# A change to a kernel

A Trainium2 kernel in Tile. Each change is traced through the code before it is run; then its result is given, and at the end why.

## The inputs

From the reference program:

~~~python
D_MODEL = 1024
BATCH = 1
SEQ = 1024
DEPTH = 1
MEM_LEN = 256
SSM_GROUP = 16
SSM_WIDTH = 768
SSM_GROUPS = SSM_WIDTH // SSM_GROUP
SSM_STATE = 64
SSM_DT_MIN = 0.001
SSM_DT_MAX = 0.1
ATT_HEAD_DIM = 64
ATT_HEADS_PER_GROUP = 4
DILATION_PATTERN = ((128, 1), (512, 4), (2048, 16))
ATT_GROUPS = len(DILATION_PATTERN)
ATT_HEADS = ATT_GROUPS * ATT_HEADS_PER_GROUP
ATT_WIDTH = ATT_HEADS * ATT_HEAD_DIM
ATT_MERGED = ATT_HEADS_PER_GROUP * ATT_HEAD_DIM
ATT_SCALE = ATT_HEAD_DIM ** -0.5
ROT_DIM = ATT_HEAD_DIM // 4
ROPE_THETA = 500000.0
XATT_HEADS = 4
XATT_HEAD_DIM = D_MODEL // XATT_HEADS
XATT_SCALE = XATT_HEAD_DIM ** -0.5
D_FF = 4 * D_MODEL
DEEPNORM_ALPHA = (2 * DEPTH) ** 0.25
DEEPNORM_BETA = (8 * DEPTH) ** -0.25
LN_EPS = 1e-5
NEG_INF = -1e30
OFF_U = 0
OFF_Q = OFF_U + SSM_WIDTH
OFF_K = OFF_Q + ATT_WIDTH
OFF_V = OFF_K + ATT_WIDTH
OFF_GS = OFF_V + ATT_WIDTH
OFF_GA = OFF_GS + D_MODEL
IN_COLS = OFF_GA + D_MODEL
~~~

The reference program's inputs, by name, type and shape:

~~~text
x: float32 [1, 1024, 1024]
mem: float32 [1, 256, 1024]
positions: int32 [1, 1024]
ln_in_g: float32 [1024]
ln_in_b: float32 [1024]
w_in: float32 [1, 1024, 5120]
b_in: float32 [1, 5120]
ssm_log_dt: float32 [1, 48]
ssm_a_re: float32 [1, 48, 64]
ssm_a_im: float32 [1, 48, 64]
ssm_b_re: float32 [1, 48, 64, 16]
ssm_b_im: float32 [1, 48, 64, 16]
ssm_c_re: float32 [1, 48, 16, 64]
ssm_c_im: float32 [1, 48, 16, 64]
ssm_d: float32 [1, 768]
w_glu: float32 [1, 768, 2048]
b_glu: float32 [1, 2048]
w_att_up: float32 [1, 256, 1024]
w_mix_out: float32 [1, 1024, 1024]
b_mix_out: float32 [1, 1024]
ln1_g: float32 [1, 1024]
ln1_b: float32 [1, 1024]
w_xq: float32 [1, 1024, 1024]
w_xkv: float32 [1, 1024, 2048]
w_xo: float32 [1, 1024, 1024]
ln2_g: float32 [1, 1024]
ln2_b: float32 [1, 1024]
w_ff1: float32 [1, 1024, 4096]
b_ff1: float32 [1, 4096]
w_ff2: float32 [1, 4096, 1024]
b_ff2: float32 [1, 1024]
ln3_g: float32 [1, 1024]
ln3_b: float32 [1, 1024]
~~~

## The kernel

This version passes the check below. Parts that the changes do not touch are left out, as marked.

~~~python
from collections import deque
from contextlib import ExitStack
import numpy as np
import concourse.bass as bass
import concourse.tile as tile
from concourse import mybir
from concourse._compat import with_exitstack
FT = mybir.dt.float32
FR = mybir.dt.float32r
I32 = mybir.dt.int32
AF = mybir.ActivationFunctionType
OP = mybir.AluOpType
AX = mybir.AxisListType
PSUM = bass.MemoryType.PSUM
DRAM = bass.MemoryType.DRAM
SEQ = 1024
D = 1024
NT = SEQ // 128
KB = D // 128
MEM = 256
G = 48
ALPHA = 2.0 ** 0.25
ATT_SCALE = 0.125
XATT_SCALE = 0.0625
LN_EPS = 1e-5
NWH = 6
NRAW = 3
MAGIC = 12582912.0
def _split_bits(v, bits, n):
    parts = []
    rest = float(v)
    for _ in range(n - 1):
        e = int(np.floor(np.log2(abs(rest))))
        q = 2.0 ** (e - bits + 1)
        p = float(np.round(rest / q) * q)
        parts.append(p)
        rest -= p
    parts.append(float(np.float32(rest)))
    return parts
HALF_PI = _split_bits(np.pi / 2, 8, 4)
LN2 = _split_bits(np.log(2.0), 12, 3)
INV_FREQ = [float(np.float32(v)) for v in (
    np.float32(500000.0) ** (-np.arange(0, 16, 2, dtype=np.float32) / np.float32(16)))]
@with_exitstack
def block_kernel(ctx, tc, I, out, dbg=None):
    nc = tc.nc
    dbg = dbg or {}
    act, dve, pool, pe, sp = nc.scalar, nc.vector, nc.gpsimd, nc.tensor, nc.sync
    ctx.enter_context(tc.manual_schedule())
    def open_pool(name, side, **kw):
        p = tc.tile_pool(name=name, bufs=1, side=side, **kw)
        return p, p.__enter__()
    def close_pool(p):
        p.__exit__(None, None, None)
    con_c, con = open_pool("con", "left")
    win_c, win = open_pool("win", "left")
    act_c, actp = open_pool("actp", "left")
    ps_c, ps = open_pool("ps", "left", space=PSUM)
    dr_c, dr = open_pool("dr", None, space=DRAM)
    cst = con.tile([128, 514], FT, name="cst")
    ident = cst[:, 0:128]
# ... lines 62 to 65 left out
    cols = con.tile([128, 70], FT, name="cols")
    dcol = con.tile([128, G], FT, name="dcol")
    hbg = con.tile([128, 16], FT, name="hbg")
    hbz = con.tile([128, 8], FT, name="hbz")
    COL_U, COL_G, COL_GLU, COL_F1 = 0, 6, 22, 38
    def mmbank(shape=(128, 512)):
        return ps.tile(list(shape), FT, name="mm", tag="mm", bufs=4)
    def axbank(shape):
        return ps.tile(list(shape), FT, name="ax", tag="ax", bufs=4)
    def mm3(o, lh, ll, rh, rl, first, last):
        pe.matmul(o, lhsT=lh, rhs=rh, start=first, stop=False)
        pe.matmul(o, lhsT=lh, rhs=rl, start=False, stop=False)
        pe.matmul(o, lhsT=ll, rhs=rh, start=False, stop=last)
    class Stream:
        def __init__(self):
            self.req = []
            self.nd = self.ns = self.nu = 0
            self.raw = {}
            self.sp = {}
        def add(self, ap, n):
            self.req.append((ap, n))
        def pump(self, limit=10 ** 9):
            while True:
                moved = False
                while self.nd < min(len(self.req), limit) and self.nd - self.ns < NRAW:
                    ap, n = self.req[self.nd]
                    t = win.tile([128, 1024], FT, name="wraw", tag="wraw", bufs=NRAW)
                    sp.dma_start(t[:, :n], ap)
                    self.raw[self.nd] = t
                    self.nd += 1
                if self.ns < self.nd and self.ns - self.nu < NWH:
                    n = self.req[self.ns][1]
                    r = self.raw.pop(self.ns)
                    h = win.tile([128, 1024], FR, name="whi", tag="whi", bufs=NWH)
                    l = win.tile([128, 1024], FR, name="wlo", tag="wlo", bufs=NWH)
                    act.copy(h[:, :n], r[:, :n])
                    dve.tensor_sub(l[:, :n], r[:, :n], h[:, :n].bitcast(FT))
                    self.sp[self.ns] = (h, l)
                    self.ns += 1
                    moved = True
                if not moved:
                    return
        def get(self, ahead=0):
            i = self.nu + ahead
            if i not in self.sp:
                self.pump()
            return self.sp[i]
        def done(self):
            self.sp.pop(self.nu)
            self.nu += 1
    W = Stream()
    a_dr = dr.tile([8, 128, 2, 512], FT, name="a_dr")
    b_dr = dr.tile([8, 128, 2, 512], FT, name="b_dr")
    u_dr = dr.tile([128, G, 128], FT, name="u_dr")
    y_dr = dr.tile([128, G, 128], FT, name="y_dr")
    h_dr = dr.tile([NT, 128, D], FT, name="h_dr")
    at_dr = dr.tile([3, SEQ, 264], FT, name="at_dr")
    g_dr = dr.tile([16, 128, SEQ], FT, name="g_dr")
    for nm, n in (("wxk", 8), ("wxv", 8), ("wu", 6), ("wxqT", 8), ("wxo", 8)):
        for i in range(n):
            W.add(I[nm][i], 1024)
    for g in range(3):
        for i in range(4):
# ... lines 129 to 143 left out
    for hc in range(8):
        for i in range(4):
            W.add(I["wff1"][4 * hc + i], 1024)
        for i in range(4):
            W.add(I["wff2"][4 * hc + i], 1024)
    stp = con
    def rstd_of(mv):
        w = stp.tile([128, 4], FT, name="rs", tag="rs", bufs=3)
        v, a, y, t = (w[:, i:i + 1] for i in range(4))
        dve.tensor_scalar(v, mv[:, 1:2], LN_EPS, None, op0=OP.add)
        dve.tensor_scalar(a.bitcast(I32), v.bitcast(I32), 1, None, op0=OP.arith_shift_right)
        dve.tensor_scalar(y.bitcast(I32), a.bitcast(I32), -1.0, float(0x5F3759DF), op0=OP.mult, op1=OP.add)
        for _ in range(3):
            dve.scalar_tensor_tensor(t, y, v, y, op0=OP.mult, op1=OP.mult)
            dve.tensor_scalar(t, t, -0.5, 1.5, op0=OP.mult, op1=OP.add)
            dve.tensor_mul(y, y, t)
        dve.scalar_tensor_tensor(t, mv[:, 0:1], -1.0, y, op0=OP.mult, op1=OP.mult)
        return y, t
    def layer_norm(x, g, b, geng=pool):
        st = stp.tile([128, 2, 6], FT, name="bst", tag="bst", bufs=3)
        mv = stp.tile([128, 2], FT, name="bmv", tag="bmv", bufs=3)
        dve.bn_stats(st[:, 0, :], x[:, 0:512])
        dve.bn_stats(st[:, 1, :], x[:, 512:1024])
        dve.bn_aggr(mv, st)
        r, nm = rstd_of(mv)
        act.activation(x, x, AF.Identity, bias=nm, scale=r)
        geng.tensor_mul(x, x, g)
        pool.tensor_add(x, x, b)
    def split_ps(hi, lo, p):
        act.copy(hi, p)
        dve.tensor_sub(lo, p, hi.bitcast(FT))
    def transpose_in(x, ah, al, t, kb0=0, nk=KB):
        for b in range(nk // 4):
            p = axbank((128, 4, 128))
            for k in range(4):
                pe.transpose(p[:, k, :], x[:, (4 * b + k) * 128:(4 * b + k + 1) * 128], ident)
            sl = (slice(None), slice(kb0 + 4 * b, kb0 + 4 * b + 4), slice(t * 128, t * 128 + 128))
            split_ps(ah[sl], al[sl], p)
    sides = []
    later = []
    def defer(n, f):
        later.append([n, f])
    def slot(tick=True):
        W.pump()
        for q in later:
            q[0] -= 1
        for q in [q for q in later if q[0] < 0]:
            later.remove(q)
            q[1]()
        if tick:
            for g in list(sides):
                if next(g, "end") == "end":
                    sides.remove(g)
    kv_c, kvp = open_pool("kv", "left")
    st_c, stl = open_pool("start", "right")
    mh = stl.tile([128, KB, MEM], FR, name="mh")
    ml = stl.tile([128, KB, MEM], FR, name="ml")
    hh = actp.tile([128, KB, SEQ], FR, name="acth", tag="acth")
    hl = actp.tile([128, KB, SEQ], FR, name="actl", tag="actl")
    xt = {}
    def load_x(t):
        xt[t] = stl.tile([128, D], FT, name="xt", tag="xt", bufs=3)
        sp.dma_start(xt[t], I["x"][t])
    xm = []
    for half in range(2):
        s = slice(4 * half, 4 * half + 4)
        xm.append(stl.tile([128, 4, MEM], FT, name="xt", tag="xt", bufs=3))
        sp.dma_start(xm[half], I["memT"][:, s])
        if half == 0:
            W.pump(1)
    for half in range(2):
        s = slice(4 * half, 4 * half + 4)
        act.copy(mh[:, s], xm[half])
        dve.tensor_sub(ml[:, s], xm[half], mh[:, s].bitcast(FT))
    W.pump(2)
    load_x(0)
    lng = stl.tile([128, D], FT, name="lng")
    lnb = stl.tile([128, D], FT, name="lnb")
    sp.dma_start(cst, I["cst"])
    W.pump(3)
    sp.dma_start(lng, I["ln_in_g"].to_broadcast([128, D]))
    sp.dma_start(lnb, I["ln_in_b"].to_broadcast([128, D]))
    W.pump(4)
    load_x(1)
    load_x(2)
    sp.dma_start(cols, I["cols"])
    sp.dma_start(dcol, I["dcol"])
    def ln_in(t):
        layer_norm(xt[t], lng, lnb)
    def ln_out(t):
        x = xt.pop(t)
        transpose_in(x, hh, hl, t)
        sp.dma_start(h_dr[t], x)
        if t + 3 < NT:
            load_x(t + 3)
    T = {}
    def make_tables(tab):
        T["rope_c"] = tab.tile([128, 24, 8], FT, name="rope_c")
        T["rope_s"] = tab.tile([128, 24, 8], FT, name="rope_s")
        T["PrR"] = tab.tile([128, G, 8], FT, name="PrR")
        T["PiR"] = tab.tile([128, G, 8], FT, name="PiR")
        T["Pr"] = tab.tile([128, G, 9], FT, name="Pr")
        T["Pi"] = tab.tile([128, G, 9], FT, name="Pi")
        T["Ebc"] = tab.tile([128, G, 16], FT, name="Ebc")
        T["Ebs"] = tab.tile([128, G, 16], FT, name="Ebs")
        T["Eac"] = tab.tile([128, G, 8], FT, name="Eac")
        T["Eas"] = tab.tile([128, G, 8], FT, name="Eas")
        T["r8"] = tab.tile([128, G], FT, name="r8")
        T["fr"] = tab.tile([128, G], FT, name="fr")
        T["fi"] = tab.tile([128, G], FT, name="fi")
        T["sfr"] = tab.tile([128, G], FT, name="sfr")
        T["sfi"] = tab.tile([128, G], FT, name="sfi")
    def ts(o, i, s1, op0, s2=None, op1=None, e=dve):
        if op1 is None:
            e.tensor_scalar(o, i, s1, None, op0=op0)
        else:
            e.tensor_scalar(o, i, s1, s2, op0=op0, op1=op1)
    def stt(o, a, s, b, op0, op1):
        dve.scalar_tensor_tensor(o, a, s, b, op0=op0, op1=op1)
    def pts(o, i, s1, op0, s2=None, op1=None, e=pool):
        ts(o, i, s1, op0, s2, op1, e)
    def mac(e, o, a, s, b, tmp):
        if e is dve:
            stt(o, a, s, b, OP.mult, OP.add)
        else:
            pts(tmp, a, s, OP.mult)
            pool.tensor_add(o, tmp, b)
    def exp_acc(e, o, x, w):
        a, k, r, p, t = w
        pts(a, x, 174.0, OP.min, -174.0, OP.max, e=e)
        pts(k, a, float(1.0 / np.log(2.0)), OP.mult, MAGIC, OP.add, e=e)
        pts(k, k, MAGIC, OP.subtract, e=e)
        mac(e, r, k, -LN2[0], a, t)
# ... lines 277 to 287 left out
        pts(p, p, 1.0, OP.add, e=e)
        yield
        pts(r, k, 0.5, OP.mult, MAGIC, OP.add, e=e)
        pts(r, r, MAGIC, OP.subtract, e=e)
        e.tensor_sub(k, k, r)
        for q in (r, k):
            pts(q, q, 127.0, OP.add, 8388608.0, OP.mult, e=e)
            e.tensor_copy(a.bitcast(I32), q)
            e.tensor_mul(p, p, a)
        e.tensor_copy(o, p)
    def sincos(e, so, co, x, w):
        k, r, q, t, h = w
        pts(k, x, float(2.0 / np.pi), OP.mult, MAGIC, OP.add, e=e)
        pts(k, k, MAGIC, OP.subtract, e=e)
        mac(e, r, k, -HALF_PI[0], x, t)
# ... lines 303 to 306 left out
        pts(t, t, MAGIC, OP.add, e=e)
        pts(t, t, MAGIC, OP.subtract, e=e)
        mac(e, k, t, -4.0, k, q)
        pts(h, k, 0.5, OP.mult, -0.25, OP.add, e=e)
        pts(h, h, MAGIC, OP.add, e=e)
        pts(h, h, MAGIC, OP.subtract, e=e)
# ... lines 313 to 328 left out
        pts(co, t, 1.0, OP.add, e=e)
# ... lines 330 to 340 left out
    def params(pp):
        bc = lambda a, n: a.rearrange("p (g o) -> p g o", o=1).to_broadcast([128, G, n])
        v = lambda a: a.rearrange("p a b -> p (a b)")
        posi = pp.tile([128, 24], I32, name="posi")
        sp.dma_start(posi, I["pos"])
        posf = pp.tile([128, 24], FT, name="posf")
        ab = pp.tile([128, 3, G], FT, name="ab")
        sp.dma_start(ab, I["ssm_a"])
        ang = pp.tile([128, 24, 8], FT, name="ang")
        w = [pp.tile([128, 8 * G], FT, name=f"scr{i}") for i in range(5)]
        wr = [pp.tile([128, 192], FT, name=f"wr{i}") for i in range(5)]
        rden = pp.tile([128, G], FT, name="rden")
        dw = pp.tile([128, G], FT, name="dw")
# ... lines 354 to 360 left out
        for _ in sincos(pool, v(T["rope_s"]), v(T["rope_c"]), v(ang), wr):
            pass
        yield
        dt = pp.tile([128, G], FT, name="dt")
        are, aim = ab[:, 1, :], ab[:, 2, :]
        yield from exp_acc(dve, dt, ab[:, 0, :], [t[:, :G] for t in w])
        mg = pp.tile([128, 2, G], FT, name="mg")
# ... lines 368 to 372 left out
        th = pp.tile([128, 8, G], FT, name="th")
        sn = pp.tile([128, 8, G], FT, name="sn")
        cn = pp.tile([128, 8, G], FT, name="cn")
# ... lines 376 to 398 left out
        n = 1
        while n < 8:
            m = min(n, 8 - n)
            a = [w[i][:, :G * m].rearrange("p (g o) -> p g o", o=m) for i in range(4)]
            br_, bi_ = (q[:, :, n:n + 1].to_broadcast([128, G, m]) for q in (T["Pr"], T["Pi"]))
            pool.tensor_mul(a[0], T["Pr"][:, :, 1:m + 1], br_)
            pool.tensor_mul(a[1], T["Pi"][:, :, 1:m + 1], bi_)
# ... lines 406 to 429 left out
    def mem_proj(nm, step):
        h_ = kvp.tile([128, 8, MEM], FR, name=nm + "h")
        l_ = kvp.tile([128, 8, MEM], FR, name=nm + "l")
        for i in range(8):
            wh, wl = W.get()
            wh, wl = (t.rearrange("p (k c) -> p k c", k=KB) for t in (wh, wl))
            p = mmbank()
            for k in range(KB):
                mm3(p[:, :MEM], wh[:, k, :], wl[:, k, :], mh[:, k, :], ml[:, k, :], k == 0, k == KB - 1)
            split_ps(h_[:, i, :], l_[:, i, :], p[:, :MEM])
            W.done()
            step(i)
            slot()
        return h_, l_
    def lnstep(base):
        def f(i):
            i += base
            if i % 3 == 0:
                ln_in(i // 3)
            elif i % 3 == 2 and i >= 5:
                ln_out((i - 5) // 3)
        return f
    kh_, kl_ = mem_proj("kh", lnstep(0))
    vh_, vl_ = mem_proj("vh", lnstep(8))
    for half in range(2):
        if half:
            close_pool(st_c)
            tab_c, tab = open_pool("tab", "right")
            make_tables(tab)
            par_c, parp = open_pool("par", "right")
            sides.append(params(parp))
        for b in range(6):
            wh, wl = W.get(0 if half else b)
            wh, wl = (t.rearrange("p (k c) -> p k c", k=KB) for t in (wh, wl))
            us = kvp.tile([128, 8, 64], FT, name="us", tag="us", bufs=2)
            p = mmbank()
            s = slice(512 * half, 512 * half + 512)
            for k in range(KB):
                mm3(p, wh[:, k, :], wl[:, k, :], hh[:, k, s], hl[:, k, s], k == 0, k == KB - 1)
            act.activation(us, p.rearrange("p (c j) -> p j c", j=8), AF.Identity,
                           bias=cols[:, COL_U + b:COL_U + b + 1], scale=1.0)
            if half:
                W.done()
            else:
                for t in {0: (4,), 1: (5,), 3: (6,), 5: (7,)}.get(b, ()):
                    ln_out(t)
                for t in {0: (6,), 2: (7,)}.get(b, ()):
                    ln_in(t)
            for g8 in range(8):
                sp.dma_start(u_dr.rearrange("(j ci) g c -> ci j g c", j=8)[:, :, 8 * b + g8, 64 * half:64 * half + 64],
                             us[16 * g8:16 * g8 + 16])
            slot()
    def abst():
        return kvp.tile([128, 512], FT, name="abst", tag="us", bufs=2)
    for cb in range(8):
        wh, wl = W.get()
        wh, wl = (t.rearrange("p (k c) -> p k c", k=KB) for t in (wh, wl))
        for ch in range(2):
# ... lines 488 to 494 left out
            ab = abst()
            act.copy(ab, p)
            sp.dma_start(a_dr[4 * ch + cb // 2, :, cb % 2, :], ab)
        W.done()
        slot()
    for c in range(2):
        for h in range(4):
            wh, wl = W.get()
            wh, wl = (t.rearrange("p (k c) -> p k c", k=2) for t in (wh, wl))
            for kh in range(2):
                p = mmbank()
                for k in range(2):
                    s = (slice(None), 2 * h + k, slice(kh * 128, kh * 128 + 128))
                    mm3(p, vh_[s], vl_[s], wh[:, k, :], wl[:, k, :], k == 0, k == 1)
                ab = abst()
                act.copy(ab, p)
                sp.dma_start(b_dr[4 * c + h, :, kh, :], ab)
            W.done()
            slot()
    while sides:
        slot()
    ts(hbg, cols[:, COL_G:COL_G + 16], 0.5, OP.mult)
    ts(hbz, cols[:, COL_GLU + 8:COL_GLU + 16], 0.5, OP.mult)
# ... lines 518 to 520 left out
    xe = ssm.tile([128, 4, 9, 16], FT, name="xe")
    cmx = [ssm.tile([128, 4, 10, 16], FT, name=f"cmx{i}") for i in range(2)]
    dts = ssm.tile([128, 4, 128], FT, name="dts")
    pool.memset(xe, 0.0)
    pool.memset(dts, 0.0)
    for t in cmx:
        pool.memset(t, 0.0)
    tt = lambda o, a, b, op: pool.tensor_tensor(o, a, b, op=op)
    def ssm_tables(b, d):
        gs = slice(4 * b, 4 * b + 4)
        raw = ssm.tile([128, 4, 4, 16], FT, name="sraw", tag="sraw", bufs=1)
        sp.dma_start(raw, I["ssm_bc"][b])
        U = ssm.tile([128, 4, 128], FT, name="U", tag="U", bufs=2)
        sp.dma_start(U, u_dr[:, gs, :])
        d["U"] = U
        f16 = lambda a: a[:, gs].rearrange("p (g o) -> p g o", o=1).to_broadcast([128, 4, 16])
        w = ssm.tile([128, 4, 4, 16], FT, name="sw", tag="sw", bufs=1)
        big = ssm.tile([128, 640], FT, name="sbig", tag="sbig", bufs=1)
# ... lines 539 to 549 left out
        bm = ssm.tile([128, 4, 8, 16], FT, name="bm", tag="bm", bufs=1)
# ... lines 551 to 568 left out
        ec = ssm.tile([128, 4, 8, 16], FT, name="ec", tag="ec", bufs=1)
        es = ssm.tile([128, 4, 8, 16], FT, name="es", tag="es", bufs=1)
# ... lines 571 to 580 left out
    def ssm_pe1(d):
# ... lines 582 to 584 left out
        bt = ssm.tile([128, 4, 128], FT, name="bt", tag="bt", bufs=1)
# ... lines 586 to 596 left out
    def ssm_pe2(b, d):
# ... lines 598 to 600 left out
        vd = ssm.tile([128, 4, 128], FT, name="vd", tag="vd", bufs=1)
        t2 = ssm.tile([128, 4, 128], FT, name="t2", tag="t2", bufs=1)
# ... lines 603 to 607 left out
        gt = ssm.tile([128, 4, 128], FT, name="gt", tag="gt", bufs=1)
# ... lines 609 to 611 left out
        t3 = ssm.tile([128, 4, 128], FT, name="t3", tag="t2", bufs=1)
# ... lines 613 to 617 left out
    def ssm_pe3(b, d):
        p = axbank((128, 4, 128))
        yo = ssm.tile([128, 4, 128], FT, name="yo", tag="vd", bufs=1)
        for g in range(4):
            pe.matmul(p[:, g, :], lhsT=dts[:, g, :], rhs=d["U"][:, g, :], start=True, stop=False)
            pe.matmul(p[:, g, 1:128], lhsT=d["cm"][:, g, 2:10, :].rearrange("p j o -> p (j o)"),
                      rhs=d["H"][:, g, 0:127], start=False, stop=True)
        for g in range(4):
            stt(yo[:, g, :], d["U"][:, g, :], dcol[:, 4 * b + g:4 * b + g + 1], p[:, g, :], OP.mult, OP.add)
        sp.dma_start(y_dr[:, 4 * b:4 * b + 4, :], yo)
    def ssm_side():
        ds = [dict() for _ in range(13)]
        for _ in ssm_tables(0, ds[0]):
            pass
        for _ in range(3):
            yield
        for b in range(12):
            ssm_pe1(ds[b])
            yield
            ssm_pe2(b, ds[b])
            if b < 11:
                for _ in ssm_tables(b + 1, ds[b + 1]):
                    pass
            yield
            yield
            ssm_pe3(b, ds[b])
            ds[b].clear()
            yield
    att_c, att = open_pool("att", "right")
    def tok(g, n):
        if g == 0:
            return 128 * n, 1, n > 0
        if g == 1:
            return n // 2 + 512 * (n % 2), 4, n % 2 > 0
        return n, 8, False
    class Tile_:
        pass
    def qkv_tile(g, n, bias):
        o = Tile_()
        o.g, o.n = g, n
        off, step, o.prev = tok(g, n)
        o.off, o.step = off, step
        sl = slice(off, off + 127 * step + 1, step)
        ws = [[t.rearrange("p (k c) -> p k c", k=2) for t in W.get(i)] for i in range(4)]
        wv = [[t.rearrange("p (k c) -> p k c", k=4) for t in W.get(4 + i)] for i in range(2)]
        last = n == 7
        p = mmbank()
        for k in range(KB):
            w = ws[k // 2]
            mm3(p, hh[:, k, sl], hl[:, k, sl], w[0][:, k % 2, :], w[1][:, k % 2, :], k == 0, k == KB - 1)
            if last and k % 2:
                W.done()
                W.pump()
        qk = att.tile([128, 8, 64], FT, name="qk", tag="qk", bufs=1)
        o.qk = qk
        dve.tensor_add(qk.rearrange("p h d -> p (h d)"), p, bias[:, 0:512])
        rt = att.tile([128, 2, 8, 2, 8], FT, name="rt", tag="rt", bufs=1)
        cb = T["rope_c"][:, 8 * g + n, :][:, None, None, :].to_broadcast([128, 8, 2, 8])
        sb = T["rope_s"][:, 8 * g + n, :][:, None, None, :].to_broadcast([128, 8, 2, 8])
        xr = qk[:, :, 0:16].rearrange("p h (a d) -> p h a d", a=2)
        dve.tensor_mul(rt[:, 0], xr, cb)
        dve.tensor_mul(rt[:, 1], xr, sb)
        dve.tensor_sub(xr[:, :, 0, :], rt[:, 0, :, 0, :], rt[:, 1, :, 1, :])
        dve.tensor_add(xr[:, :, 1, :], rt[:, 0, :, 1, :], rt[:, 1, :, 0, :])
        yield o
        p = mmbank()
        for k in range(KB):
            w = wv[k // 4]
            mm3(p[:, :256], hh[:, k, sl], hl[:, k, sl], w[0][:, k % 4, :], w[1][:, k % 4, :], k == 0, k == KB - 1)
            if last and k % 4 == 3:
                W.done()
                W.pump()
        o.v = att.tile([128, 256], FT, name="v", tag="v", bufs=4)
        dve.tensor_add(o.v, p[:, :256], bias[:, 512:768])
    def att_T(o):
        p = axbank((128, 4, 128))
        q = o.qk.rearrange("p (a h) d -> p a (h d)", a=4)
        for a in range(4):
            pe.transpose(p[:, a, :], q[:, a, :], ident)
        o.qkT = att.tile([128, 4, 128], FT, name="qkT", tag="qkT", bufs=3)
        act.copy(o.qkT, p)
    def att_S(o, pv):
        lo = 0 if o.prev else 128
        o.st = att.tile([128, 264], FT, name="st", tag="st", bufs=2)
        o.P = att.tile([128, 4, 256], FT, name="P", tag="P", bufs=1)
        nm = att.tile([128, 4], FT, name="nm", tag="nm", bufs=2)
        p = [axbank((128, 2, 256)) for _ in range(2)]
        for b in range(2):
            for a in range(0 if o.prev else 1, 2):
                for h2 in range(2):
                    r = slice(64 * h2, 64 * h2 + 64)
                    k = (o if a else pv).qkT
                    pe.matmul(p[h2][:, b, 128 * a:128 * a + 128], lhsT=o.qkT[r, b, :], rhs=k[r, 2 + b, :],
                              start=True, stop=True)
        for h in range(4):
            mk = mask_par if o.g == 2 else mask_band[:, lo:256]
            dve.tensor_tensor_reduce(out=o.P[:, h, lo:256], in0=p[h % 2][:, h // 2, lo:256], in1=mk, scale=1.0,
                                     scalar=-3e38, op0=OP.add, op1=OP.max, accum_out=o.st[:, 260 + h:261 + h])
        dve.tensor_scalar(nm, o.st[:, 260:264], -ATT_SCALE, None, op0=OP.mult)
        for h in range(4):
            act.activation(o.P[:, h, lo:256], o.P[:, h, lo:256], AF.Exp, bias=nm[:, h:h + 1], scale=ATT_SCALE,
                           accum_out=o.st[:, 256 + h:257 + h])
    def att_PT(o):
        lo = 0 if o.prev else 1
        o.PT = att.tile([128, 4, 2, 128], FT, name="PT", tag="PT", bufs=1)
        for b in range(2):
            p = axbank((128, 2, 2, 128))
            for h2 in range(2):
                for a in range(lo, 2):
                    pe.transpose(p[:, h2, a, :], o.P[:, 2 * b + h2, a * 128:a * 128 + 128], ident)
            eng = act.copy if b else dve.tensor_copy
            eng(o.PT[:, 2 * b:2 * b + 2, lo:2, :], p[:, :, lo:2, :])
    def att_PV(o, pv):
        p = axbank((128, 256))
        for h in range(4):
            hs = slice(64 * h, 64 * h + 64)
            if o.prev:
                pe.matmul(p[:, hs], lhsT=o.PT[:, h, 0, :], rhs=pv.v[:, hs], start=True, stop=False)
            pe.matmul(p[:, hs], lhsT=o.PT[:, h, 1, :], rhs=o.v[:, hs], start=not o.prev, stop=True)
        act.copy(o.st[:, 0:256], p)
        sp.dma_start(at_dr[o.g, o.off:o.off + 127 * o.step + 1:o.step, :], o.st)
    prevs = {}
    pend = deque()
    def att_flush(n):
        while len(pend) > n:
            pend.popleft()()
    sides.append(ssm_side())
    hist = []
    for g in range(3):
        bias = att.tile([128, 768], FT, name="bq", tag="bq", bufs=1)
        sp.dma_start(bias, I["b_qkv"][g:g + 1, :].to_broadcast([128, 768]))
        for n in range(8):
            gen = qkv_tile(g, n, bias)
            o = next(gen)
            hist.append(o)
            i = len(hist) - 1
            if i >= 3:
                att_PV(hist[i - 3], hist[i - 4] if i >= 4 else None)
            if i >= 2:
                att_PT(hist[i - 2])
            slot()
            next(gen, None)
            if i >= 1:
                att_S(hist[i - 1], hist[i - 2] if i >= 2 else None)
            att_T(o)
            slot()
    def att_tail():
        i = len(hist)
        for e in range(3):
            att_PV(hist[i - 3 + e], hist[i - 4 + e])
            if e < 2:
                att_PT(hist[i - 2 + e])
            if e < 1:
                att_S(hist[i - 1], hist[i - 2])
            yield
    g_tail = att_tail()
    sides.insert(0, g_tail)
    state = {"att": att_c, "ssm": ssm_c}
    def merge_side():
        yf_c, yf = open_pool("yf", "left")
        state["yf"] = yf_c
        ath = yf.tile([128, 2, SEQ], FR, name="ath")
        atl = yf.tile([128, 2, SEQ], FR, name="atl")
        yh = yf.tile([128, 6, SEQ], FR, name="yh")
        yl = yf.tile([128, 6, SEQ], FR, name="yl")
        state.update(ath=ath, atl=atl, yh=yh, yl=yl)
        def load(t):
            a = mg_p.tile([128, 3, 264], FT, name="am", tag="am", bufs=3)
            sp.dma_start(a, at_dr[:, 128 * t:128 * t + 128, :].rearrange("g p f -> p g f"))
            return a
        mg_c, mg_p = open_pool("mg", "right")
        state["mg"] = mg_c
        nxt = load(0)
        que = deque()
        def m_tail(t, a):
            p = axbank((128, 2, 128))
            for k in range(2):
                pe.transpose(p[:, k, :], a[:, 0, 128 * k:128 * k + 128], ident)
            s = slice(128 * t, 128 * t + 128)
            split_ps(ath[:, :, s], atl[:, :, s], p)
        for t in range(NT):
            a = nxt
            w = mg_p.tile([128, 32], FT, name="mw", tag="mw", bufs=2)
# ... lines 801 to 803 left out
            dve.tensor_max(M, M, a[:, 2, 260:264])
            dve.tensor_sub(dd, a[:, :, 260:264], M[:, None, :].to_broadcast([128, 3, 4]))
            act.activation(e, dd, AF.Exp, scale=ATT_SCALE)
            dve.tensor_mul(dd, e, a[:, :, 256:260])
            dve.tensor_add(den, dd[:, 0, :], dd[:, 1, :])
# ... lines 809 to 822 left out
        def y_a(i):
            b, jh = divmod(i, 2)
            y = mg_p.tile([128, 4, 128], FT, name="yb", tag="am", bufs=3)
            for g8 in range(8):
                sp.dma_start(y[16 * g8:16 * g8 + 16],
                             y_dr.rearrange("(j ci) g c -> ci j g c", j=8)[:, 4 * jh:4 * jh + 4, 8 * b + g8, :])
            return y
        def y_b(y):
            v = mg_p.tile([128, 4, 128], FT, name="yv", tag="yv", bufs=1)
            pool.tensor_mul(v, y, y)
            pool.tensor_scalar(v, v, 0.044715, 1.0, op0=OP.mult, op1=OP.add)
            pool.tensor_mul(v, v, y)
            return v
        def y_c(i, y, v):
            b, jh = divmod(i, 2)
            js = slice(4 * jh, 4 * jh + 4)
            act.activation(v, v, AF.Tanh, scale=float(np.sqrt(2.0 / np.pi)))
            dve.scalar_tensor_tensor(v, v, 1.0, y, op0=OP.add, op1=OP.mult)
            vp = v.rearrange("p j c -> p c j")
            yhb, ylb = (q[:, b, :].rearrange("p (c j) -> p c j", j=8)[:, :, js] for q in (yh, yl))
            act.activation(yhb, vp, AF.Copy, scale=0.5)
            dve.scalar_tensor_tensor(ylb, vp, 0.5, yhb.bitcast(FT), op0=OP.mult, op1=OP.subtract)
# ... lines 845 to 855 left out
    def launch_merge():
        if merged[0] or sides:
            return
        close_pool(state["att"])
        close_pool(state["ssm"])
        close_pool(tab_c)
        g = merge_side()
        sides.append(g)
        merged[0] = True
    sg_c, sgp = open_pool("sgp", "left")
    for b in range(16):
        wh, wl = W.get()
        wh, wl = (t.rearrange("p (k c) -> p k c", k=KB) for t in (wh, wl))
        for half in range(2):
# ... lines 870 to 873 left out
            sg = sgp.tile([128, 512], FT, name="sg", tag="sg", bufs=2)
# ... lines 875 to 889 left out
    xh = actp.tile([128, KB, SEQ], FR, name="acth", tag="acth")
    xl = actp.tile([128, KB, SEQ], FR, name="actl", tag="actl")
    for m in range(8):
        gl = {}
        for j in range(2):
            for half in range(2):
                gl[j, half] = mx.tile([128, 512], FT, name="gl", tag=f"gl{j}", bufs=1 if j else 2)
# ... lines 897 to 900 left out
        for half in range(2):
# ... lines 902 to 905 left out
            sb[half] = mx.tile([128, 512], FT, name="sb", tag="sb", bufs=2)
            act.activation(sb[half], p, AF.Tanh, bias=hbz[:, m:m + 1], scale=0.5)
            pool.tensor_scalar(sb[half], sb[half], 0.5, 0.5, op0=OP.mult, op1=OP.add)
        W.done()
        slot()
        wz = [t.rearrange("p (k c) -> p k c", k=KB) for t in W.get()]
        for half in range(2):
            p = mmbank()
# ... lines 914 to 918 left out
        W.done()
        slot()
        wz = [t.rearrange("p (k c) -> p k c", k=KB) for t in W.get()]
        for half in range(2):
            g2 = mx.tile([128, 512], FT, name="gl", tag="gl1", bufs=1)
# ... lines 924 to 929 left out
            dve.tensor_add(g2, g2, sb[half])
            act.copy(xh[:, m, s], g2)
            dve.tensor_sub(xl[:, m, s], g2, xh[:, m, s].bitcast(FT))
        W.done()
        slot()
    close_pool(mx_c)
    close_pool(state["yf"])
    nat_c, nat = open_pool("nat", "left")
    hn = nat.tile([128, NT, D], FT, name="hn")
    def nat_gemm(ah, al, evac):
        for c in range(2):
            for t in range(NT):
                ws = [[w.rearrange("p (k c) -> p k c", k=2) for w in W.get(i)] for i in range(4)]
                p = mmbank()
                sl = slice(128 * t, 128 * t + 128)
                for k in range(KB):
                    w = ws[k // 2]
                    mm3(p, ah[:, k, sl], al[:, k, sl], w[0][:, k % 2, :], w[1][:, k % 2, :], k == 0, k == KB - 1)
                    if t == NT - 1 and k % 2:
                        W.done()
                        W.pump()
                evac(c, t, p)
                slot()
    rows_c, rows = open_pool("rows", "right")
    def load_rows(*names):
        r = []
        for i, n in enumerate(names):
            t = rows.tile([128, D], FT, name=f"row{i}", tag=f"row{i}", bufs=1)
            sp.dma_start(t, I[n].to_broadcast([128, D]))
            r.append(t)
        return r
    for t in range(NT):
        sp.dma_start(hn[:, t, :], h_dr[t])
    g1, b1, bm_ = load_rows("ln1_g", "ln1_b", "b_mix")
    pool.tensor_scalar(bm_, bm_, 1.0 / ALPHA, None, op0=OP.mult)
    for t in range(NT):
        pool.tensor_add(hn[:, t, :], hn[:, t, :], bm_)
    def evac_mix(c, t, p):
        cs = slice(512 * c, 512 * c + 512)
        dve.scalar_tensor_tensor(hn[:, t, cs], hn[:, t, cs], ALPHA, p, op0=OP.mult, op1=OP.add)
        if c == 1:
            layer_norm(hn[:, t, :], g1, b1, dve)
            defer(3, lambda: transpose_in(hn[:, t, :], xh, xl, t))
    nat_gemm(xh, xl, evac_mix)
    ptp_c, ptp = open_pool("ptp", "right")
    ph = ptp.tile([128, 4, SEQ], FR, name="ph")
    pl = ptp.tile([128, 4, SEQ], FR, name="pl")
    def evac_xs(c, t, p):
        pp = rows.tile([128, 512], FT, name="pp", tag=f"row{(8 * c + t) % 3}", bufs=1)
        pv = p.rearrange("p (h m) -> p h m", h=2)
        w = stp.tile([128, 8], FT, name="xw", tag="xw", bufs=2)
        dve.reduce_max(w[:, 0:2], pv, axis=AX.X)
        dve.tensor_scalar(w[:, 2:4], w[:, 0:2], -XATT_SCALE, None, op0=OP.mult)
        for h in range(2):
            act.activation(pp[:, 256 * h:256 * h + 256], pv[:, h, :], AF.Exp, bias=w[:, 2 + h:3 + h], scale=XATT_SCALE,
                           accum_out=w[:, 4 + h:5 + h])
        dve.reciprocal(w[:, 6:8], w[:, 4:6])
        for h in range(2):
            dve.tensor_scalar(pp[:, 256 * h:256 * h + 256], pp[:, 256 * h:256 * h + 256], w[:, 6 + h:7 + h], None,
                              op0=OP.mult)
        if c == 0:
            defer(2, lambda: transpose_in(pp, ph, pl, t, 0, 4))
        else:
            defer(2, lambda: transpose_in(pp, xh, xl, t, 0, 4))
    nat_gemm(xh, xl, evac_xs)
    class Cat:
        def __init__(self, a, b):
            self.a, self.b = a, b
        def __getitem__(self, s):
            p, k, c = s
            return self.a[p, k, c] if k < 4 else self.b[p, k - 4, c]
    g2_, b2_, bf2 = load_rows("ln2_g", "ln2_b", "b_ff2")
    def tail_xo(t):
        transpose_in(hn[:, t, :], xh, xl, t)
        defer(5, lambda: dve.scalar_tensor_tensor(hn[:, t, :], hn[:, t, :], ALPHA, bf2, op0=OP.mult, op1=OP.add))
    def evac_xo(c, t, p):
        cs = slice(512 * c, 512 * c + 512)
        dve.scalar_tensor_tensor(hn[:, t, cs], hn[:, t, cs], ALPHA, p, op0=OP.mult, op1=OP.add)
        if c == 1:
            layer_norm(hn[:, t, :], g2_, b2_, dve)
            defer(3, lambda: tail_xo(t))
    nat_gemm(Cat(ph, xh), Cat(pl, xl), evac_xo)
    fh, fl = ph, pl
    for hc in range(8):
        if hc == 7:
            g3, b3 = load_rows("ln3_g", "ln3_b")
        for half in range(2):
            s = slice(512 * half, 512 * half + 512)
            for i in range(4):
                w = [t.rearrange("p (k c) -> p k c", k=KB) for t in W.get(0 if half else i)]
                p = mmbank()
                for k in range(KB):
                    mm3(p, w[0][:, k, :], w[1][:, k, :], xh[:, k, s], xl[:, k, s], k == 0, k == KB - 1)
                r = sgp.tile([128, 512], FT, name="sg", tag="sg", bufs=2)
                j = COL_F1 + 4 * hc + i
                act.activation(r, p, AF.Relu, bias=cols[:, j:j + 1], scale=1.0)
                pool.tensor_mul(r, r, r)
                act.copy(fh[:, i, s], r)
                dve.tensor_sub(fl[:, i, s], r, fh[:, i, s].bitcast(FT))
                if half:
                    W.done()
                slot()
        last = hc == 7
        for c, t in [(c, t) for t in range(NT) for c in range(2)] if last else [(c, t) for c in range(2) for t in range(NT)]:
            cs = slice(512 * c, 512 * c + 512)
            p = mmbank()
            sl = slice(128 * t, 128 * t + 128)
            ws = [[w.rearrange("p (k c) -> p k c", k=2) for w in W.get(2 * c * last + i)] for i in range(2)]
            for k in range(4):
                w = ws[k // 2]
                mm3(p, fh[:, k, sl], fl[:, k, sl], w[0][:, k % 2, :], w[1][:, k % 2, :], k == 0, k == 3)
                if t == NT - 1 and k % 2 and not last:
                    W.done()
                    W.pump()
            dve.tensor_add(hn[:, t, cs], hn[:, t, cs], p)
            if last and c == 1:
                layer_norm(hn[:, t, :], g3, b3, dve)
                sp.dma_start(out[128 * t:128 * t + 128, :], hn[:, t, :])
            slot()
    close_pool(ptp_c)
    close_pool(rows_c)
    close_pool(nat_c)
    close_pool(sg_c)
    close_pool(act_c)
    close_pool(win_c)
    close_pool(con_c)
    close_pool(ps_c)
    close_pool(dr_c)
def _layout(inputs):
    A = {k: np.asarray(v) for k, v in inputs.items()}
    f = np.float32
    c = np.ascontiguousarray
    def colblk(w):
        k, n = w.shape
        return c(w.reshape(k // 128, 128, n // 128, 128).transpose(2, 1, 0, 3).reshape(n // 128, 128, k))
    def natblk(w):
        k, n = w.shape
        return c(w.reshape(k // 256, 2, 128, n // 512, 512).transpose(3, 0, 2, 1, 4).reshape(-1, 128, 1024))
    w_in, b_in = A["w_in"][0], A["b_in"][0]
    o = {}
    o["x"] = c(A["x"].reshape(NT, 128, D))
    o["memT"] = c(A["mem"][0].T.reshape(KB, 128, MEM).transpose(1, 0, 2))
    pos = A["positions"][0]
    p = np.arange(128)
# ... lines 1074 to 1081 left out
    U, Q, K_, V, GS = 0, 768, 1536, 2304, 3072
    o["cols"] = c(np.concatenate([b_in[U:Q].reshape(6, 128), b_in[GS:].reshape(16, 128),
                                  A["b_glu"][0].reshape(16, 128), A["b_ff1"][0].reshape(32, 128)], 0).T)
    o["dcol"] = c(np.tile(A["ssm_d"][0].reshape(G, 16).T, (8, 1)))
    o["b_qkv"] = c(np.stack([np.concatenate([b_in[s + 256 * g:s + 256 * g + 256] for s in (Q, K_, V)])
                             for g in range(3)]))
    o["wxk"], o["wxv"] = colblk(A["w_xkv"][0][:, :D]), colblk(A["w_xkv"][0][:, D:])
# ... lines 1089 to 1101 left out
    o["wff2"] = c(np.concatenate([natblk(w2[512 * i:512 * i + 512]) for i in range(8)]))
    dup = lambda a: np.concatenate([a, a], 0)
    o["ssm_a"] = c(np.stack([np.broadcast_to(A["ssm_log_dt"][0], (128, G)), dup(A["ssm_a_re"][0].T),
                             dup(A["ssm_a_im"][0].T)], 1))
    br, bi = (A[k][0].transpose(1, 0, 2) for k in ("ssm_b_re", "ssm_b_im"))
    cr, ci = (A[k][0].transpose(2, 0, 1) for k in ("ssm_c_re", "ssm_c_im"))
    cat = lambda a, b: np.concatenate([a, b], 0)
    bc = np.stack([cat(br, bi), cat(bi, br), cat(cr, ci), cat(ci, cr)], 1)
    o["ssm_bc"] = c(bc.reshape(128, 4, 12, 4, 16).transpose(2, 0, 1, 3, 4))
# ... lines 1111 to 1120 left out
def kernel(**inputs):
    import concourse.bacc as _bacc
    from concourse.bass_utils import run_bass_kernel_spmd as _run
    nc = _bacc.Bacc("TRN2", target_bir_lowering=False, num_devices=1)
    arrays = {f"in_{k}_dram": a for k, a in _layout(inputs).items()}
    I = {k[3:-5]: nc.dram_tensor(k, a.shape, mybir.dt.from_np(a.dtype), kind="ExternalInput").ap()
         for k, a in arrays.items()}
    out = nc.dram_tensor("out_0_dram", (SEQ, D), FT, kind="ExternalOutput").ap()
    with tile.TileContext(nc) as tc:
        block_kernel(tc, I, out)
    r = _run(nc, [arrays], core_ids=[0])
    return r.results[0]["out_0_dram"].reshape(1, SEQ, D)
~~~

## The check

Each version is built for the chip and then run in the instruction-level simulator with its race detector on. The run must end, and the outputs must be finite and agree with the reference within bounds. A version can fail by a data race, a semaphore race, a deadlock, NaN or inf, wrong values, a read of memory that it has not written, or a refusal by the build. The simulator fills memory that was never written with NaN and refuses most reads of bytes that still belong to an earlier tile. Tile gives a tile its slot at its first write; tiles of one tag take their slots in the order in which the code first writes them, while other ready work may be reordered; a deadlock over slots is found when the kernel is built.

## Change 1, to the kernel above

~~~diff
--- before.py
+++ after.py
@@ -24,7 +24,7 @@
 XATT_SCALE = 0.0625
 LN_EPS = 1e-5
 NWH = 6
-NRAW = 3
+NSTART = 38
 MAGIC = 12582912.0
 def _split_bits(v, bits, n):
     parts = []
@@ -87,9 +87,12 @@
         def pump(self, limit=10 ** 9):
             while True:
                 moved = False
-                while self.nd < min(len(self.req), limit) and self.nd - self.ns < NRAW:
+                while self.nd < min(len(self.req), limit) and self.nd - self.ns < (3 if self.nd < NSTART else 2):
                     ap, n = self.req[self.nd]
-                    t = win.tile([128, 1024], FT, name="wraw", tag="wraw", bufs=NRAW)
+                    if self.nd < NSTART and self.nd % 3 == 2:
+                        t = kvp.tile([128, 1024], FT, name="wrx", tag="wrx", bufs=1)
+                    else:
+                        t = win.tile([128, 1024], FT, name="wraw", tag="wraw", bufs=2)
                     sp.dma_start(t[:, :n], ap)
                     self.raw[self.nd] = t
                     self.nd += 1
@@ -147,28 +150,31 @@
         for i in range(4):
             W.add(I["wff2"][4 * hc + i], 1024)
     stp = con
-    def rstd_of(mv):
-        w = stp.tile([128, 4], FT, name="rs", tag="rs", bufs=3)
-        v, a, y, t = (w[:, i:i + 1] for i in range(4))
-        dve.tensor_scalar(v, mv[:, 1:2], LN_EPS, None, op0=OP.add)
-        dve.tensor_scalar(a.bitcast(I32), v.bitcast(I32), 1, None, op0=OP.arith_shift_right)
-        dve.tensor_scalar(y.bitcast(I32), a.bitcast(I32), -1.0, float(0x5F3759DF), op0=OP.mult, op1=OP.add)
-        for _ in range(3):
-            dve.scalar_tensor_tensor(t, y, v, y, op0=OP.mult, op1=OP.mult)
-            dve.tensor_scalar(t, t, -0.5, 1.5, op0=OP.mult, op1=OP.add)
-            dve.tensor_mul(y, y, t)
-        dve.scalar_tensor_tensor(t, mv[:, 0:1], -1.0, y, op0=OP.mult, op1=OP.mult)
-        return y, t
-    def layer_norm(x, g, b, geng=pool):
-        st = stp.tile([128, 2, 6], FT, name="bst", tag="bst", bufs=3)
-        mv = stp.tile([128, 2], FT, name="bmv", tag="bmv", bufs=3)
-        dve.bn_stats(st[:, 0, :], x[:, 0:512])
-        dve.bn_stats(st[:, 1, :], x[:, 512:1024])
-        dve.bn_aggr(mv, st)
-        r, nm = rstd_of(mv)
-        act.activation(x, x, AF.Identity, bias=nm, scale=r)
-        geng.tensor_mul(x, x, g)
-        pool.tensor_add(x, x, b)
+    def ln_norm(xs):
+        n = len(xs)
+        st = stp.tile([128, 2, 2, 6], FT, name="bst", tag="bst", bufs=2)
+        mv = stp.tile([128, 2, 2], FT, name="bmv", tag="bmv", bufs=2)
+        w = stp.tile([128, 4, 2], FT, name="rs", tag="rs", bufs=2)
+        for i, x in enumerate(xs):
+            for j in range(2):
+                dve.bn_stats(st[:, i, j, :], x[:, 512 * j:512 * j + 512])
+        for i in range(n):
+            dve.bn_aggr(mv[:, i, :], st[:, i])
+        v, z, t, r = (w[:, i, :n] for i in range(4))
+        dve.tensor_scalar(v, mv[:, :n, 1], LN_EPS, None, op0=OP.add)
+        dve.tensor_scalar(z.bitcast(I32), v.bitcast(I32), -0.5, float(0x5F3759DF), op0=OP.mult, op1=OP.add)
+        for c in (3.0, 12.0, 768.0):
+            dve.tensor_mul(t, z, z)
+            dve.tensor_mul(t, t, v)
+            dve.scalar_tensor_tensor(z, t, -c, z, op0=OP.add, op1=OP.mult)
+        dve.tensor_scalar(r, z, -1.0 / 8192, None, op0=OP.mult)
+        dve.scalar_tensor_tensor(t, z, 1.0 / 8192, mv[:, :n, 0], op0=OP.mult, op1=OP.mult)
+        for i, x in enumerate(xs):
+            act.activation(x, x, AF.Identity, bias=w[:, 2, i:i + 1], scale=w[:, 3, i:i + 1])
+    def ln_affine(xs, g, b, geng):
+        for x in xs:
+            geng.tensor_mul(x, x, g)
+            pool.tensor_add(x, x, b)
     def split_ps(hi, lo, p):
         act.copy(hi, p)
         dve.tensor_sub(lo, p, hi.bitcast(FT))
@@ -202,12 +208,12 @@
     hl = actp.tile([128, KB, SEQ], FR, name="actl", tag="actl")
     xt = {}
     def load_x(t):
-        xt[t] = stl.tile([128, D], FT, name="xt", tag="xt", bufs=3)
+        xt[t] = stl.tile([128, D], FT, name="xt", tag="xt", bufs=4)
         sp.dma_start(xt[t], I["x"][t])
     xm = []
     for half in range(2):
         s = slice(4 * half, 4 * half + 4)
-        xm.append(stl.tile([128, 4, MEM], FT, name="xt", tag="xt", bufs=3))
+        xm.append(stl.tile([128, 4, MEM], FT, name="xt", tag="xt", bufs=4))
         sp.dma_start(xm[half], I["memT"][:, s])
         if half == 0:
             W.pump(1)
@@ -217,6 +223,7 @@
         dve.tensor_sub(ml[:, s], xm[half], mh[:, s].bitcast(FT))
     W.pump(2)
     load_x(0)
+    load_x(1)
     lng = stl.tile([128, D], FT, name="lng")
     lnb = stl.tile([128, D], FT, name="lnb")
     sp.dma_start(cst, I["cst"])
@@ -224,19 +231,24 @@
     sp.dma_start(lng, I["ln_in_g"].to_broadcast([128, D]))
     sp.dma_start(lnb, I["ln_in_b"].to_broadcast([128, D]))
     W.pump(4)
-    load_x(1)
     load_x(2)
+    load_x(3)
     sp.dma_start(cols, I["cols"])
     sp.dma_start(dcol, I["dcol"])
-    def ln_in(t):
-        layer_norm(xt[t], lng, lnb)
+    def ln_in(q):
+        xs = [xt[2 * q], xt[2 * q + 1]]
+        ln_norm(xs)
+        ln_affine(xs, lng, lnb, pool)
     def ln_out(t):
         x = xt.pop(t)
         transpose_in(x, hh, hl, t)
         sp.dma_start(h_dr[t], x)
-        if t + 3 < NT:
-            load_x(t + 3)
+        if t + 4 < NT:
+            load_x(t + 4)
     T = {}
+    def load_bq(g):
+        T["bq", g] = tab.tile([128, 768], FT, name="bq", tag="bq", bufs=2)
+        sp.dma_start(T["bq", g], I["b_qkv"][g:g + 1, :].to_broadcast([128, 768]))
     def make_tables(tab):
         T["rope_c"] = tab.tile([128, 24, 8], FT, name="rope_c")
         T["rope_s"] = tab.tile([128, 24, 8], FT, name="rope_s")
@@ -441,13 +453,14 @@
             step(i)
             slot()
         return h_, l_
+    LN_IN = {1: 0, 7: 1}
+    LN_OUT = {7: 0, 8: 1, 14: 2, 15: 3}
     def lnstep(base):
         def f(i):
-            i += base
-            if i % 3 == 0:
-                ln_in(i // 3)
-            elif i % 3 == 2 and i >= 5:
-                ln_out((i - 5) // 3)
+            if base + i in LN_IN:
+                ln_in(LN_IN[base + i])
+            if base + i in LN_OUT:
+                ln_out(LN_OUT[base + i])
         return f
     kh_, kl_ = mem_proj("kh", lnstep(0))
     vh_, vl_ = mem_proj("vh", lnstep(8))
@@ -456,6 +469,8 @@
             close_pool(st_c)
             tab_c, tab = open_pool("tab", "right")
             make_tables(tab)
+            load_bq(0)
+            load_bq(1)
             par_c, parp = open_pool("par", "right")
             sides.append(params(parp))
         for b in range(6):
@@ -471,10 +486,10 @@
             if half:
                 W.done()
             else:
-                for t in {0: (4,), 1: (5,), 3: (6,), 5: (7,)}.get(b, ()):
+                if b in (0, 2):
+                    ln_in(2 + b // 2)
+                for t in {3: (4, 5), 5: (6, 7)}.get(b, ()):
                     ln_out(t)
-                for t in {0: (6,), 2: (7,)}.get(b, ()):
-                    ln_in(t)
             for g8 in range(8):
                 sp.dma_start(u_dr.rearrange("(j ci) g c -> ci j g c", j=8)[:, :, 8 * b + g8, 64 * half:64 * half + 64],
                              us[16 * g8:16 * g8 + 16])
@@ -744,8 +759,9 @@
     sides.append(ssm_side())
     hist = []
     for g in range(3):
-        bias = att.tile([128, 768], FT, name="bq", tag="bq", bufs=1)
-        sp.dma_start(bias, I["b_qkv"][g:g + 1, :].to_broadcast([128, 768]))
+        bias = T["bq", g]
+        if g == 1:
+            load_bq(2)
         for n in range(8):
             gen = qkv_tile(g, n, bias)
             o = next(gen)
@@ -961,21 +977,28 @@
     for t in range(NT):
         sp.dma_start(hn[:, t, :], h_dr[t])
     g1, b1, bm_ = load_rows("ln1_g", "ln1_b", "b_mix")
-    pool.tensor_scalar(bm_, bm_, 1.0 / ALPHA, None, op0=OP.mult)
-    for t in range(NT):
-        pool.tensor_add(hn[:, t, :], hn[:, t, :], bm_)
+    def ln_pair(t, g, b, tail, n0, n1):
+        xs = [hn[:, t - 1, :], hn[:, t, :]]
+        def first():
+            ln_norm(xs)
+            defer(1, lambda: ln_affine(xs, g, b, dve))
+        def last():
+            tail(t - 1)
+            tail(t)
+        defer(n0, first)
+        defer(n1, last)
     def evac_mix(c, t, p):
         cs = slice(512 * c, 512 * c + 512)
         dve.scalar_tensor_tensor(hn[:, t, cs], hn[:, t, cs], ALPHA, p, op0=OP.mult, op1=OP.add)
-        if c == 1:
-            layer_norm(hn[:, t, :], g1, b1, dve)
-            defer(3, lambda: transpose_in(hn[:, t, :], xh, xl, t))
+        pool.tensor_add(hn[:, t, cs], hn[:, t, cs], bm_[:, cs])
+        if c == 1 and t % 2:
+            ln_pair(t, g1, b1, lambda u: transpose_in(hn[:, u, :], xh, xl, u), 1, 5)
     nat_gemm(xh, xl, evac_mix)
     ptp_c, ptp = open_pool("ptp", "right")
     ph = ptp.tile([128, 4, SEQ], FR, name="ph")
     pl = ptp.tile([128, 4, SEQ], FR, name="pl")
     def evac_xs(c, t, p):
-        pp = rows.tile([128, 512], FT, name="pp", tag=f"row{(8 * c + t) % 3}", bufs=1)
+        pp = (sgp if t % 2 else ptp).tile([128, 512], FT, name="sg", tag="sg", bufs=2)
         pv = p.rearrange("p (h m) -> p h m", h=2)
         w = stp.tile([128, 8], FT, name="xw", tag="xw", bufs=2)
         dve.reduce_max(w[:, 0:2], pv, axis=AX.X)
@@ -1005,9 +1028,8 @@
     def evac_xo(c, t, p):
         cs = slice(512 * c, 512 * c + 512)
         dve.scalar_tensor_tensor(hn[:, t, cs], hn[:, t, cs], ALPHA, p, op0=OP.mult, op1=OP.add)
-        if c == 1:
-            layer_norm(hn[:, t, :], g2_, b2_, dve)
-            defer(3, lambda: tail_xo(t))
+        if c == 1 and t % 2:
+            ln_pair(t, g2_, b2_, tail_xo, 0, 4)
     nat_gemm(Cat(ph, xh), Cat(pl, xl), evac_xo)
     fh, fl = ph, pl
     for hc in range(8):
@@ -1042,10 +1064,18 @@
                     W.done()
                     W.pump()
             dve.tensor_add(hn[:, t, cs], hn[:, t, cs], p)
-            if last and c == 1:
-                layer_norm(hn[:, t, :], g3, b3, dve)
-                sp.dma_start(out[128 * t:128 * t + 128, :], hn[:, t, :])
+            if last and c == 1 and (t % 2 or t == 6):
+                ts_ = [t] if t >= 6 else [t - 1, t]
+                xs = [hn[:, u, :] for u in ts_]
+                ln_norm(xs)
+                def fin(ts_=ts_, xs=xs):
+                    ln_affine(xs, g3, b3, dve)
+                    for u, x in zip(ts_, xs):
+                        sp.dma_start(out[128 * u:128 * u + 128, :], x)
+                defer(1, fin)
             slot()
+    while later:
+        slot()
     close_pool(ptp_c)
     close_pool(rows_c)
     close_pool(nat_c)
~~~

### Trace

1. Diff, in order.
 - `NRAW` goes, `NSTART = 38` arrives. `pump` takes raw tiles from `win` tag `wraw` (2 slots) and, for early indices with `nd % 3 == 2`, from `kvp` tag `wrx` (1 slot).
 - `rstd_of`/`layer_norm` become `ln_norm`/`ln_affine` over one or two rows; tags `bst`, `bmv`, `rs` have 2 slots.
 - `xt` has 4 slots; loads are reordered; `ln_in` takes a pair; `ln_out` reloads `t + 4`.
 - `bq` moves from `att` to `tab`, 2 slots, through `load_bq`.
 - `LN_IN`/`LN_OUT` and the half-0 schedule change.
 - `bm_` is added after the GEMM; `ln_pair` defers norm, affine and transposes.
 - `pp` moves from the `row*` tags to `sg` in `sgp`/`ptp`.
 - The final norm is paired and deferred, with a drain loop.

2. Raw ring. Requests before the attention weights: 8+8+6+8+8 = 38, equal to `NSTART`. First trips: 0 and 1 in `wraw`, 2 in `wrx`; index 3 needs `ns >= 1`, so the split reading raw 0 is already emitted. Any three consecutive indices hold two `wraw` and one `wrx`. At the border, 37 needs `ns >= 35`: outstanding 35 (`wrx`), 36, 37. Index 38 needs `ns >= 37`: outstanding 37, 38, two slots. Index 36 has been split. No tile waits for a reader emitted after it.

3. Is `kvp` alive for each `wrx`? It opens before `W.pump(1)`. The last `wrx` is 35, and the loops through `b_dr` retire all 38 requests with `W.done()`. The closing of `kv` is in lines 518 to 520, left out, but those follow the loops. Closed.

4. `xt` ring: xm0, xm1, x0, x1, then x2 over xm0 and x3 over xm1. Both `xm` readers (`act.copy`, `tensor_sub`) are emitted before `load_x(2)`. Steps: 1 norms x0, x1; 7 norms x2, x3, then `ln_out(0)` loads x4 in x0's slot after its store; 8 loads x5; 14 and 15 load x6, x7. Half 0: b=0 norms 4, 5; b=2 norms 6, 7; b=3 and b=5 transpose them. Half 0 reads tokens 0 to 511, ready by step 15; half 1 reads the rest, ready after b=5 and before `close_pool(st_c)`.

5. `ln_norm` algebra. Let y be the estimate and y' = -0.5·y·(v·y²-3). Trip c=3: z = -2·y1. Trip c=12: (4v·y1²-12)·(-2·y1) = 16·y2. Trip c=768: 256(v·y2²-3)·16·y2 = -8192·y3. Then `r` = y3 and `t` = -mean·y3; bias reads `w[:, 2]` and scale `w[:, 3]`, which are `t` and `r`. The seed takes int32 bits in fp32 arithmetic; the Trainium skill gives exactness only below 2^24, so low bits round, about 64 units in a mantissa of 2^23, harmless to a seed with three Newton trips. The missing shift is replaced by -0.5. All operands are SBUF on Vector. For n=1 only column 0 is written and read. Correct.

6. `bq`: `load_bq(0)` and `(1)` run after `tab` is bound. `load_bq(2)` at g=1 takes slot 0; the last reader of `T["bq", 0]`, the `o.v` add of n=7, was emitted by `next(gen, None)` in g=0. `tab` closes in `launch_merge`, only with `sides` empty, after the loop.

7. Space in bytes, limit about 212,800 (the Trainium skill's SBUF page: about 208 KiB usable).
 - `con` as printed, padded to 32: about 3040. `win` 8192+49152 = 57344, `actp` 65536, `kv` 32768+4096+4096 = 40960; left 166880.
 - Start: `stl` 16384+16384+8192 = 40960, sum 207840.
 - Params: `tab` 18240+6144 = 24384; printed `par` tiles 18624; sum 209888. Params lines are partly left out; the printed tiles fit.
 - Attention: `win` falls by 4096, `tab` rises by 6144, `att` falls by 3072: net -1024.
 - Projection: 125920 + `sgp` 4096 + `hn` 32768 + `rows` 12288 + `ptp` 32768+4096 = 211936, fits by about 900; the new `sg` pair replaces the dropped `wraw` slot.

8. Mix deferral. An entry n fires on slot n+1; one appended while firing counts from the next slot. Pair (t-1, t): norm on slot 2, affine on slot 4, transposes on slot 6. t=1: transposes on mix slot 6, before xs t=0. t=3: after xs t=0, read at xs t=2. t=5: after xs t=2, read at 4. t=7: after xs t=4, read at 6. The overwritten `xh` columns were read by mix c=1 already. The bias: ALPHA·h + p, then + `bm_`, same sum as before; the Pool add has only SBUF operands, and each row's norm is emitted later.

9. Do late affines collide with `rows`? `g1`, `b1` are read until xs slot t=2, and `pp` no longer takes `row*` tags; `load_rows` for ln2 comes after the whole xs GEMM. `pp`: t even in `ptp`, odd in `sgp`, 2 slots each; tile t+4 takes t's slot and t's transposes fire after t+2. Safe. `pp` 6 and 7 transpose after xo t=0 and 1, before xo reads token tiles 6 and 7.

10. xo pair: norm slot 1, affine slot 3, tail slot 5. t=3: tail at xo slot 7, before ff half 0 reads tokens 0 to 511. t=7: tail at the fourth ff1 slot (i=3, half 0), immediately before half 1 reads tokens 768 to 1023. This is the tightest place, and the count holds. Its scaling fires 6 slots later, slot 10, after (c=0, t=1) of ff2; the first add to tile 6 is at t=6. t=5: scaling at slot 8. All scales precede the adds and follow the transposes.

11. Tail: t=1, 3, 5 give pairs, t=6 and 7 single rows; all eight are stored. `fin` binds its lists as defaults, so late binding is harmless. t=7's entry remains at 0 after its slot; `while later: slot()` fires it. `W.pump()` has no requests and `g3`, `b3` are live until `rows_c` closes.

12. Forecast. No fault found. The riskiest new access is the half-1 read of `xh` for token tiles 6 and 7, closed by `ln_pair(t, g2_, b2_, tail_xo, 0, 4)`, whose fifth slot precedes half 1. Remaining doubt is the space margin in the params phase and the integer seed. A pass is expected.

Verdict before the run: it passes the check (chance of passing: 88 in 100).

### Result

The version passed the check.

## Why change 1 passed

A near version deadlocked:

~~~text
DeadlockException: Deadlock detected!
Tile pp_9045 (needed by I-9049, InstActivation from kernel.py::1007) is waiting for a slot of tag 'row0' of pool 'rows' (bufs=1); all of that tag's slots are held by row0_8421.
Tile wraw_9420 (needed by I-9421, InstDMACopy from kernel.py::96) is waiting for a slot of tag 'wraw' (without tag= or offset=, a tile's tag is its name) of pool 'win' (bufs=2); all of that tag's slots are held by wraw_8999, wraw_9011.
If the tiles on a line above must be live at the same time, raise bufs= for their tag or give some of them another tag.
  line 1159, in kernel: with tile.TileContext(nc) as tc:
~~~

From that version to this one:

~~~diff
--- before.py
+++ after.py
@@ -999,5 +999,5 @@
     pl = ptp.tile([128, 4, SEQ], FR, name="pl")
     def evac_xs(c, t, p):
-        pp = rows.tile([128, 512], FT, name="pp", tag=f"row{(8 * c + t) % 3}", bufs=1)
+        pp = (sgp if t % 2 else ptp).tile([128, 512], FT, name="sg", tag="sg", bufs=2)
         pv = p.rearrange("p (h m) -> p h m", h=2)
         w = stp.tile([128, 8], FT, name="xw", tag="xw", bufs=2)
~~~

The easiest break is the life of `g1` in tag `row0`. `ln_pair` for t = 7 is queued in the last mix evacuation. With `defer(n0, first)` and n0 = 1, the norm comes in the slot after `evac_xs(0, 0)`. Its `defer(1, lambda: ln_affine(xs, g, b, dve))` comes in the slot after `evac_xs(0, 2)`, where `g1` is last read.

The near version took `pp` from `tag=f"row{(8 * c + t) % 3}"` with one slot. That is `row0` at t = 0, and its first writer is the `AF.Exp` activation. That activation waits for the release of `g1`, but the release needs row tiles 6 and 7 multiplied by `g1`. Those multiplies need norm activations queued behind the stuck one on ScalarE, whose instructions `tc.manual_schedule()` keeps in the order written. The message names `pp_9045`, `InstActivation` and holder `row0_8421`. That holder is `g1`, the only tile named `row0` that is created before the `pp` tiles. The `wraw_9420` line is likely a follow-on: raw tiles wait for splits behind the blocked work.

The passing line `(sgp if t % 2 else ptp).tile(...)` takes `pp` out of `rows`. Each pool's `sg` tag has two slots. Tile t + 4 reuses t's slot, and t's transposes are emitted in the slot after t + 2. The deciding rule comes from the message: a tile waits while all slots of its tag are held.

On a chip. No chip run of this version is shown, and a pass in the simulator leaves that open.

The trace in hindsight. The forecast was right. Step 9 decided it: it kept `g1` and `b1` live until xs t = 2 and noted that `pp` no longer takes the `row*` tags. It did not say that the old tags would deadlock, and step 12 ranked the half-1 read of `xh` as riskier.

The slot counts of steps 8 to 10, the ring of step 2 and the sums of step 7 (166880, 207840, 209888, 211936) recount the same.

The pass settles the doubts over the params-phase space and the integer seed for this build and these inputs in the simulator. Step 3 rested on the left-out close of `kv`, and the params sum of step 7 on the printed tiles only.

To carry over. When a norm's affine step is deferred past the end of a loop, count the slot where its gain and bias rows are last read. Check that no later tile of the same single-slot tag has its first write before that read.
